# A change to a kernel

A Trainium2 kernel in raw Bass. Each change is traced through the code before it is run; then its result is given, and at the end why.

## The inputs

From the reference program:

~~~python
D_MODEL = 2048
BATCH = 1
SEQ = 256
DEPTH = 1
ATTN_WIDTH = D_MODEL // 2
ATTN_HEAD_DIM = 128
N_ATTN_HEADS = ATTN_WIDTH // ATTN_HEAD_DIM
SSM_WIDTH = D_MODEL - ATTN_WIDTH
SSM_HEAD_DIM = 64
N_SSM_HEADS = SSM_WIDTH // SSM_HEAD_DIM
N_SSM_GROUPS = 2
SSM_HEADS_PER_GROUP = N_SSM_HEADS // N_SSM_GROUPS
D_STATE = 128
SSM_CONV = 4
SSM_CHUNK = 256
SSM_CONV_CH = SSM_WIDTH + 2 * N_SSM_GROUPS * D_STATE
MOBA_BLOCK = 256
MOBA_TOPK = 3
MOBA_Q_CHUNK = 32
REL_BUCKETS = 32
REL_MAX_DIST = 128
FFN_DIM = 5632
FFN_CONV = 3
IN_COLS = 3 * ATTN_WIDTH + 2 * SSM_WIDTH + 2 * N_SSM_GROUPS * D_STATE + N_SSM_HEADS
EPS = 1e-6
GRID_W = 64
MEM_LEN = 256
NA_HEADS = 8
NA_HEAD_DIM = 128
NA_WIDTH = NA_HEADS * NA_HEAD_DIM
NA_ROWS_MAX = 8
NA_COLS = 16
MLA_HEADS = 8
MLA_Q_RANK = 512
MLA_KV_RANK = 256
MLA_NOPE_DIM = 128
MLA_ROPE_DIM = 64
MLA_V_DIM = 128
MLA_QK_DIM = MLA_NOPE_DIM + MLA_ROPE_DIM
MLA_WIDTH = MLA_HEADS * MLA_V_DIM
ROPE_THETA = 10000.0
Q_BLOCK = 128
X_HEADS = 4
def setup_inputs(seed=0):
    out = dict(first_inputs(seed))
    for name, value in second_inputs(seed + 1).items():
        if name != "x":
            out[name + "_2"] = value
    return out
def setup_inputs(seed=0):
    import zlib
    import numpy as np
    out = dict(_drawn_inputs(seed))
    spreads = {}
    factors = {'norm_mix_g': 2.761,
     'conv_ssm_b': 8.0,
     'd_skip': 4.111,
     'ssm_norm_g': 3.47,
     'norm_ffn_g': 3.278,
     'conv_ffn_b': 8.0,
     'ln_mix_2': 2.926,
     'q_norm_2': 8.0,
     'kv_norm_2': 4.916,
     'na_out_norm_2': 5.122,
     'mla_out_norm_2': 5.479,
     'ln_mem_2': 8.0,
     'mem_norm_2': 8.0,
     'ln_ffn_2': 5.037,
     'final_norm_2': 2.789}
    for name, (base, spread) in spreads.items():
        noise = np.random.default_rng([zlib.crc32(name.encode()), seed]).standard_normal(out[name].shape)
        drawn = base * np.exp(spread * noise) if base else spread * noise
        out[name] = __import__('jax').numpy.asarray(drawn.astype(out[name].dtype))
    for name, factor in factors.items():
        out[name] = (out[name] * factor).astype(out[name].dtype)
    return out
~~~

## The kernel

This version passes the check below. Parts that the changes do not touch are left out, as marked.

~~~python
from contextlib import ExitStack
import numpy as np
import concourse.bass as bass
from concourse import mybir
F32 = mybir.dt.float32
F32R = mybir.dt.float32r
I32 = mybir.dt.int32
ALU = mybir.AluOpType
ACT = mybir.ActivationFunctionType
AX_X = mybir.AxisListType.X
P = 128
D = 2048
S = 256
# ... lines 14 to 25 left out
REL = 512
GRID = 64
STREAM = [("xk", 16), ("xv", 16), ("xs", 8), ("dt", 1), ("bz", 12), ("qkv", 24), ("wb", 8), ("wa", 8), ("up", 88), ("down", 44),
# ... lines 29 to 35 left out
H0 = {k: 2 * v for k, v in T0.items()}
GROUPS = [("msum", 1), ("xk", 4), ("xv", 4), ("xs", 2), ("dt", 1), ("bz", 3), ("qkv", 6), ("wb", 4), ("wa", 4), ("up", 22), ("down", 2),
          ("wc", 2), ("wq", 2), ("krot", 1), ("wk", 8), ("uq", 3), ("rot", 1), ("ukv", 4), ("wa2", 6),
          ("wb2", 6), ("xq", 7), ("xo", 7), ("gu", 22), ("down2", 2)]
G0, _g = {}, 0
for _name, _n in GROUPS:
    G0[_name] = _g
# ... lines 43 to 60 left out
VEC = [("c", 16), ("b_ada", 96), ("mix_g", 16), ("attn_g", 8), ("ssm_g", 8), ("cs_w", 48),
       ("cs_b", 12), ("dskip", 8), ("ffn_g", 16), ("cf_b", 88), ("cf_w", 264),
# ... lines 63 to 116 left out
def block_program(nc, stream, ada, xT, memT, vecs, consts, onehot, relb, rpb_dram, fin_row, out, rel_small,
                  rel_dram, k_dram, v_dram):
    ctx = ExitStack()
    with ctx:
        def sb(name, shape, dt=F32):
            return ctx.enter_context(nc.sbuf_tensor(name, shape, dt))
        def sem(name):
            return ctx.enter_context(nc.semaphore(name))
# ... lines 125 to 157 left out
        bias = work[:, 0:1024].rearrange("p (r n) -> p r n", r=2)
# ... lines 159 to 161 left out
        conv = work[:, 0:2048].rearrange("p (r c t) -> p r c t", r=2, t=S)
# ... lines 163 to 165 left out
        ps = ctx.enter_context(nc.psum_tensor("ps", [P, 8, 512], F32))
# ... lines 167 to 172 left out
        row_a, row_b, row_c = rstd[:, 0:S], rstd[:, S:2 * S], rstd[:, 2 * S:3 * S]
        def part(k):
            return stage_v[:, k * S:(k + 1) * S]
        def part2(k):
            return scratch[:, k * S:(k + 1) * S]
        fin_ln = small[:, 48:64]
        fin_sq, fin_v, fin_u, fin_y = small[:, 48:56], small[:, 56:58], small[:, 58:60], small[:, 60:62]
        def res_tok(q):
            return res[:, 4 * q:4 * q + 4, :].rearrange("p (t c) n -> p t (c n)", t=2)
        def turned_quad(q):
            return ps[:, 4 + 2 * (q % 2):6 + 2 * (q % 2), :]
        def tok(i, t):
            return small[:, 40 + 4 * i + t:41 + 4 * i + t]
        def over_chunks(row, n):
            return row.unsqueeze(1).broadcast_to([P, n, S])
        def sq2(k, n=4):
            return sq[:, k % 2, 0:n * S].rearrange("p (c t) -> p c t", t=S)
        def tmp_of(k):
            return tmp[:, k % 2, :].rearrange("p (c t) -> p c t", t=S)
        def head_gain(h):
            return col("na_g", h) if h < 8 else col("mla_g", h - 8)
        def x_out():
            return ps[:, 6:8, :].rearrange("p b (c t) -> p (b c) t", t=S)
        def ffn_pair(p):
            return work[:, 2048 + p % 4 * 512:2560 + p % 4 * 512].rearrange("p (c t) -> p c t", t=S)
        def early(k):
            return arena[:, 10240 + k * S:10240 + (k + 1) * S]
        def ada_part(p):
            return ps[:, 4 + 2 * p:6 + 2 * p, :].rearrange("p b n -> p (b n)")
        def stage(g):
            return arena[:, g * 1024:(g + 1) * 1024]
        s_const, s_vec, first_landed = sem("s_const"), sem("s_vec"), sem("first_landed")
        s_res = [sem(f"s_res{q}") for q in range(4)]
        s_mem = [sem(f"s_mem{q}") for q in range(4)]
        raw_landed = [sem(f"raw_landed{i}") for i in range(RAW)]
        ada_landed = [sem(f"ada_landed{i}") for i in range(4)]
        hi_ready, lo_ready = sem("hi_ready"), sem("lo_ready")
        half_used = sem("half_used")
        evac = [sem("evac0"), sem("evac1")]
        evac_b = sem("evac_b")
        ones_ready = sem("ones_ready")
        ada_used, ada_summed, mod_ready = sem("ada_used"), sem("ada_summed"), sem("mod_ready")
        dve_step = sem("dve_step")
# ... lines 216 to 222 stand in the diff
        spill = [sem(f"spill{g}") for g in range(8)]
        reload_done, y_scaled = sem("reload_done"), sem("y_scaled")
        s_ready, max_ready, exp_done, p_ready = (sem("s_ready"), sem("max_ready"),
                                                 sem("exp_done"), sem("p_ready"))
        pt_ready, pt_copied, o_ready, o_evac = (sem("pt_ready"), sem("pt_copied"),
                                                sem("o_ready"), sem("o_evac"))
        c_ready = sem("c_ready")
        dt_exp, dt_done = sem("dt_exp"), sem("dt_done")
        dt_copied, dt_turned = sem("dt_copied"), sem("dt_turned")
        xt_ready, xt_copied, gram_ready, gram_masked = (sem("xt_ready"), sem("xt_copied"),
                                                        sem("gram_ready"), sem("gram_masked"))
        seg_ready, seg_summed, decay_ready, m_ready, y_ready, y_done = (
            sem("seg_ready"), sem("seg_summed"), sem("decay_ready"), sem("m_ready"),
            sem("y_ready"), sem("y_done"))
        rot_ready, rot_done = sem("rot_ready"), sem("rot_done")
        out_ready, out_scaled, out_own, s_out = sem("out_ready"), sem("out_scaled"), sem("out_own"), sem("s_out")
        s_gain, rt_ready, rt_copied = sem("s_gain"), sem("rt_ready"), sem("rt_copied")
        tok_done, last_y, fsq_ready, fin_ready = sem("tok_done"), sem("last_y"), sem("fsq_ready"), sem("fin_ready")
        sq2_ready, sq2_done = sem("sq2_ready"), sem("sq2_done")
        r_ready, r_summed, row_ready = sem("r_ready"), sem("r_summed"), sem("row_ready")
        tok_ps, tok_ready = sem("tok_ps"), sem("tok_ready")
        last_res, last_sq = sem("last_res"), sem("last_sq")
        wa_pair, log_ready, root_ready = sem("wa_pair"), sem("log_ready"), sem("root_ready")
        fs_ready, fh_ready, fl_ready = sem("fs_ready"), sem("fh_ready"), sem("fl_ready")
        xr_ready, mod_scaled = sem("xr_ready"), sem("mod_scaled")
        lc_ready, two_added = sem("lc_ready"), sem("two_added")
        fg_ready, hsq_ready, gs_ready = sem("fg_ready"), sem("hsq_ready"), sem("gs_ready")
        def col(name, i=0, n=1):
            return vec[:, V0[name] + i:V0[name] + i + n]
        def const(name, a=0, b=None):
            width = dict(CONST)[name]
            return con[:, C0[name] + a:C0[name] + (width if b is None else b)]
        def acc(G):
            return ps[:, 2 * (G % 2):2 * (G % 2) + 2, :].rearrange("p b (c t) -> p (b c) t", t=S)
        def acc_pair(G):
            return ps[:, 2 * (G % 2):2 * (G % 2) + 2, :].rearrange("p f (a t) -> p f a t", a=2)
        def acc_two(g):
            return ps[:, 4 * (g % 2):4 * (g % 2) + 4, :].rearrange("p c (a t) -> p c a t", t=S)
        def low_sums(g):
            return work[:, 2048 + g % 2 * 1024:3072 + g % 2 * 1024].rearrange("p (c t) -> p c t", t=S)
        def acc_tok(G):
            return ps[:, 2 * (G % 2):2 * (G % 2) + 2, :]
# ... lines 265 to 269 left out
        def head_out(u, chunks):
            if chunks == 1:
                return ps[:, 6 + u % 2:7 + u % 2, 0:S]
            return acc(u)[:, 0:chunks, :]
# ... lines 274 to 283 left out
        def _(sp):
            def stream_tile(t, first=False, i=None, step=4):
                if not first:
                    sp.wait_ge(lo_ready, 2 * t - 2 * RAW + 2 if i is None else i * 2 * step + (2 * t - 2 * RAW + 2))
                sp.dma_start(raw[:, t % RAW], stream[t if i is None else i * step + t])\
                  .then_inc(raw_landed[t % RAW], 16)
            def ada_row(n):
                if ADA_LAST[n] is not None:
# ... lines 292 to 371 left out
        def _(pool):
            pool.memset(ones[:, :], 1.0).then_inc(ones_ready, 1)
            def low_part(h, i=None):
                pool.wait_ge(hi_ready, h + 1 if i is None else i * 8 + (h + 1))
# ... lines 376 to 383 left out
        def _(act):
            def hi(h, base):
                n = base if h is None else h + base
                tile_slot = (base // 2) % 4
                count = 16 * (base // 8 + 1)
                if h is None and base == 0:
                    act.wait_ge(first_landed, 16)
                else:
                    act.wait_ge(raw_landed[tile_slot], count if h is None else h * 2 + count)
                if h is not None or base >= SLOTS:
                    act.wait_ge(half_used, n - SLOTS + 1)
                act.copy(w_hi[:, base % 4],
                         raw[:, tile_slot, (base % 2) * HALF:(base % 2 + 1) * HALF]).then_inc(hi_ready, 1)
            def his(base, n, h=None):
                for i in range(n):
                    hi(h, base + i)
            def group_done(halves):
                act.wait_ge(half_used, halves)
            def gained(dst, src, gain, n=4):
                for j in range(n):
                    ins = act.activation(dst[:, j, :], src[:, j, :], ACT.Copy, scale=gain(j))
                return ins
            def square2(k, src, n=4):
                if k >= 2:
                    act.wait_ge(sq2_done, k - 1)
                act.activation(sq2(k, n), src, ACT.Square).then_inc(sq2_ready, 1)
            def res_quad(q):
                return res[:, 4 * q:4 * q + 4, :]
            def operand(name, q, at, free):
                k = tmp_before(name) + q
                act.wait_ge(tmp_ready, k + 1)
                act.wait_ge(half_used, free)
                act.copy(a_hi[:, at:at + 4, :], tmp_of(k)).then_inc(ah_ready, 1)
            def load_bias(u, kind, h):
                slot = bias[:, u % 2, :]
                if kind == "moba":
                    for qt in range(2):
                        src = bass.AP(rel_dram.tensor, h * P * REL + S - 1 - P * qt, [[REL - 1, P], [1, seen(u, qt)]])
                        act.dma_start(slot[:, keys(u, qt)], src).then_inc(bias_landed[u % 2], 16)
                else:
                    act.dma_start(slot, rpb_dram[h]).then_inc(bias_landed[u % 2], 16)
            def exp_head(u):
                act.wait_ge(max_ready, u + 1)
                src = logit[:, u % 2, :] if u < 16 else ps[:, 4 + u % 2, :]
                for qt in range(2):
                    ins = act.activation(prob[:, u % 2, keys(u, qt)], src[:, keys(u, qt)],
                                         ACT.Exp, bias=small[:, 4 * (u % 2) + qt:4 * (u % 2) + qt + 1],
                                         scale=1.0 if u < 16 else 192 ** -0.5,
# ... lines 432 to 441 left out
            def head_operand(u, queries, at, gain, free):
# ... lines 443 to 445 left out
                act.wait_ge(half_used, free)
                act.activation(a_hi[:, at, :], o, ACT.Copy, scale=gain).then_inc(ah_ready, 1)
# ... lines 448 to 451 left out
            act.activation(small[:, 16:32], col("c", 0, 16), ACT.Silu).then_inc(c_ready, 1)
            memory = region(0, 16)
            his(0, 1)
            for q in range(4):
# ... lines 456 to 458 left out
                gained(tmp_of(q), memory[:, 4 * q:4 * q + 4, :], lambda j: col("mem_g", 4 * q + j)).then_inc(tmp_ready, 1)
# ... lines 460 to 468 left out
            def mix_operand(q):
# ... lines 470 to 472 left out
                for j in range(4):
                    c = 4 * q + j
                    ins = act.activation(t[:, j, :], t[:, j, :], ACT.Identity, bias=mod[:, 1, c:c + 1],
                                         scale=mod[:, 0, c:c + 1])
                ins.then_inc(tmp_ready, 1)
                operand("mix", q, 4 * q, 58 + 2 * q)
            for h in range(2, 64):
                hi(None, h + 3)
                if h == 3:
                    square2(2, memory[:, 8:12, :])
                if h == 4:
                    square2(3, memory[:, 12:16, :])
                if h == 6:
                    act.wait_ge(rel_row, 1)
                    act.dma_start(rel_small, tab_row).then_inc(scr_stored, 16)
                if h in (29, 31, 33, 35):
                    q = (29, 31, 33, 35).index(h)
                    act.wait_ge(s_res[q], 16)
                    square2(K0["mix"] + q, res_quad(q))
                if h in (44, 50, 57):
                    g = (44, 50, 57).index(h)
                    group_done(40 + 8 * g)
                    G = G0["xv"] + g
                    if g == 0:
                        act.wait_ge(tok_ready, 1)
                    st = stage(4 + g).rearrange("p (t n) -> p t n", t=2)
                    for t in range(2):
                        ins = act.activation(st[:, t, :], acc_tok(G)[:, t, :], ACT.Copy, scale=tok(0, t))
                    ins.then_inc(evac[G % 2], 1)
                    if g == 2:
                        spill_out(6)
                if h == 61:
                    act.wait_ge(mod_ready, 2)
                    act.wait_ge(mod_scaled, 1)
                    mix_operand(0)
                if h == 62:
                    mix_operand(1)
            group_done(64)
            G = G0["xv"] + 3
            st = stage(7).rearrange("p (t n) -> p t n", t=2)
            for t in range(2):
                ins = act.activation(st[:, t, :], acc_tok(G)[:, t, :], ACT.Copy, scale=tok(0, t))
            ins.then_inc(evac[G % 2], 1)
            mix_operand(2)
            his(67, 1)
            mix_operand(3)
            spill_out(7)
            for g in range(2):
                spill_out(g)
            hx, hb, hq = H0["xs"], H0["bz"], H0["qkv"]
            def rel_rows(j):
# ... lines 524 to 530 stand in the diff
            his(hx + 12, 1)
# ... lines 532 to 542 stand in the diff
            act.activation(dts[:, 3, 0:16], col("alog", 0, 16), ACT.Exp).then_inc(dt_exp, 1)
            his(hb + 16, 3)
            for j in range(2):
                group_done(hb + 16 + 8 * j)
                G = G0["bz"] + 1 + j
                if j == 0:
                    act.wait_ge(ada_used, ADA_Z)
                act.activation(z_r[:, 4 * j:4 * j + 4, :], acc(G), ACT.Silu).then_inc(evac[G % 2], 1)
                if j == 0:
                    his(hb + 19, 8)
            for g in (0, 1, 4, 5):
                act.wait_ge(spill[g], 16)
            def qkv_out(g):
                G = G0["qkv"] + g
                group_done(hq + 8 * g + 8)
                if g == 2:
                    act.wait_ge(spill[2], 16)
                    act.wait_ge(spill[3], 16)
                if g == 0:
                    act.wait_ge(ada_used, ADA_Q)
                if g < 4:
                    act.copy(region(0, 16)[:, 4 * g:4 * g + 4, :], acc(G)).then_inc(evac[G % 2], 1)
                else:
                    j = g - 4
                    act.copy(v_r[:, :, 512 * j:512 * j + 512], acc_tok(G)).then_inc(evac[G % 2], 1)
            def mixs_high(q):
                act.wait_ge(y_scaled, q + 1)
                act.wait_ge(half_used, hq + 46 + 2 * q)
                act.copy(a_hi[:, 8 + 4 * q:12 + 4 * q, :], z_r[:, 4 * q:4 * q + 4, :]).then_inc(ah_ready, 1)
            def beside(a, b):
                for h in range(a, b):
                    hi(None, h + 3)
                    if h in (hq + 5, hq + 7):
                        spill_out(2 + (h - hq - 5) // 2)
                    if h == hq + 9:
                        act.wait_ge(scr_stored, 16)
                    if h in (hq + 9, hq + 11, hq + 13, hq + 15):
                        rel_rows((h - hq - 9) // 2)
                    if h + 1 == H0["wb"]:
                        mixs_high(1)
                    if h + 2 == H0["wb"]:
                        mixs_high(0)
                    if h < H0["wb"] and (h + 1 - hq) % 8 == 0:
                        qkv_out((h - hq) // 8)
            def segment_in(h):
# ... lines 588 to 590 left out
                act.activation(r[:, 0:S], tri, ACT.Copy, scale=dts[:, 11, h:h + 1])
                act.activation(r[:, S:S + P], tri[:, 0:P], ACT.Copy, scale=dts[:, 11, 16 + h:17 + h])\
# ... lines 593 to 617 left out
            def moba_operand(u):
                head_operand(u, q_r[:, u, :], u, col("attn_g", u), hq + 41 + u // 2)
# ... lines 620 to 655 left out
            act.activation(row_b, ps[:, 4, 0:S], ACT.Ln, scale=1.0 / D, bias=small[:, 36:37]).then_inc(log_ready, 1)
            act.wait_ge(log_ready, 1)
            act.activation(row_a, row_b, ACT.Exp, scale=-0.5).then_inc(root_ready, 1)
            for c in range(16):
                act.wait_ge(fs_ready, c + 1)
                if c == 0:
                    act.wait_ge(half_used, hu)
                act.activation(a_hi[:, c, :], ffn_pair(c // 2)[:, c % 2, :], ACT.Identity, bias=mod[:, 4, c:c + 1])\
                   .then_inc(fh_ready, 1)
            his(hu + 4, 4)
            def ffn_silu(par, G, i=None):
                act.wait_ge(evac[G % 2], G // 2 + 1 if i is None else i + (G // 2 + 1))
                act.activation(conv[:, par, 0:2, :], conv[:, par, 0:2, :], ACT.Silu).then_inc(silu_ready, 1)
            def hidden_high(name, n):
# ... lines 670 to 675 left out
                act.wait_ge(half_used, H0[name] + (2 * n - 6 if n < 2 else 4 * (n - 1) + late))
# ... lines 677 to 691 left out
            def second_sums(name, g, i=None):
                halves = H0[name] + 8 * g + 8
                act.wait_ge(half_used, halves if i is None else i * 16 + halves)
                taken = g - 1 if name == "up" else 22 + g - 3
                if taken > 0:
                    act.wait_ge(two_added, taken if i is None else i * 2 + taken)
# ... lines 698 to 722 left out
            def fin_squares(q):
                square2(K0["lnmix"] + 2 * q, res_quad(q))
                act.wait_ge(sq2_ready, K0["lnmix"] + 2 * q + 1)
                gained(res_quad(q), res_quad(q), lambda j: col("fin_g", 4 * q + j)).then_inc(fg_ready, 1)
# ... lines 727 to 750 left out
            gained(ckv_r[:, 0:4, :], ckv_r[:, 0:4, :], lambda j: col("q_g", j)).then_inc(tmp_ready, 1)
# ... lines 752 to 755 left out
            gained(ckv_r[:, 4:6, :], ckv_r[:, 4:6, :], lambda j: col("kv_g", j), 2).then_inc(tmp_ready, 1)
# ... lines 757 to 765 left out
            def side(i):
                if i == 2:
                    act.wait_ge(tmp_ready, t_qkv + 1)
                    act.wait_ge(half_used, hw2 + 58)
                    act.copy(a_hi[:, 8:12, :], ckv_r[:, 0:4, :]).then_inc(ah_ready, 1)
                if i == 3:
                    act.wait_ge(tmp_ready, t_qkv + 2)
                    act.wait_ge(half_used, hw2 + 59)
                    act.copy(a_hi[:, 12:14, :], ckv_r[:, 4:6, :]).then_inc(ah_ready, 1)
                if i in (14, 15):
# ... lines 776 to 780 left out
                    for t in range(2):
                        ins = act.activation(v2_r[:, t, 512 * j:512 * j + 512], acc_tok(G)[:, t, :], ACT.Copy,
                                             scale=tok(1, t))
# ... lines 784 to 800 left out
            hb2, hx = H0["wb2"], H0["xq"]
# ... lines 802 to 809 left out
            def operand_of(name, q, from_, free, gain):
                residual_ready(from_)(q)
                with_gain(name, q, lambda j: col(gain, 4 * q + j))
# ... lines 813 to 820 left out
            for q in range(2, 4):
                operand_of("lnmem", q, "wb2", hx, "lnmem_g")
            his(hx + 4, 2)
            square2(K0["lnmem"] + 2, res_quad(2))
            his(hx + 6, 1)
            square2(K0["lnmem"] + 3, res_quad(3))
            his(hx + 7, 4)
            def exp_x(u):
                act.wait_ge(max_ready, u + 1)
                for qt in range(2):
                    ins = act.activation(prob[:, u % 2, qt * S:(qt + 1) * S], ps[:, 4, qt * S:(qt + 1) * S],
                                         ACT.Exp, bias=small[:, 4 * (u % 2) + qt:4 * (u % 2) + qt + 1],
                                         scale=512 ** -0.5,
# ... lines 834 to 838 left out
            def xo_high(q, src):
                act.wait_ge(half_used, hx + 29 + q)
                act.copy(a_hi[:, 4 * q:4 * q + 4, :], src).then_inc(ah_ready, 1)
            for x in range(4):
                h0 = hx + 8 * x + 8
# ... lines 844 to 860 left out
                else:
                    act.wait_ge(half_used, hx + 32)
# ... lines 863 to 867 left out
            def ffn_gain(q):
                residual_ready("xo")(q)
                with_gain("lnffn", q, lambda j: col("lnffn_g", 4 * q + j))
# ... lines 871 to 889 left out
            def gate_silu(par, g, i=None):
                act.wait_ge(gs_ready, g + 1 if i is None else i * 2 + (g + 1))
                act.activation(conv[:, par, 0:2, :], conv[:, par, 0:2, :], ACT.Silu).then_inc(silu_ready, 1)
# ... lines 893 to 906 left out
            def gate_two(g, i=None):
                h = None if i is None else i * 16
# ... lines 909 to 934 left out
            def fin2_scaled(t):
                act.wait_ge(fin_ready, t + 1)
                for q in range(2):
                    y = res_tok(q)[:, t, :]
                    act.activation(y, y, ACT.Copy, scale=fin_y[:, t:t + 1]).then_inc(out_scaled if q == 0 else out_own, 1)
# ... lines 940 to 952 left out
        def _(pe):
            def wait_half(h, i=None, step=0):
                pe.wait_ge(lo_ready, h + 1 if i is None else i * step + (h + 1))
            def wait_high(h, i=None, step=0):
                pe.wait_ge(hi_ready, h + 1 if i is None else i * step + (h + 1))
            def half_T(h, out4, c0, first, last, chunks=4, i=None, step=0):
# ... lines 959 to 961 left out
                for k in range(2):
                    for f in range(chunks):
                        o, w = out4[:, f, :], cols(k, f)
                        pe.matmul(o, w_hi[:, h % SLOTS, w], a_hi[:, c0 + k, :], start=first and k == 0 and f % 2 == 0,
# ... lines 966 to 973 left out
                mm.then_inc(half_used, 1)
            def half_chunks(h, g, c0, first, last, chunks_ready):
# ... lines 976 to 978 left out
                for k in range(2):
                    pe.wait_ge(fh_ready, chunks_ready + k)
                    for f in range(4):
                        pe.matmul(acc_two(g)[:, f, 0, :], w_hi[:, h % SLOTS, cols(k, f)], a_hi[:, c0 + k, :],
                                  start=first and k == 0, stop=False, skip_group_check=True)
# ... lines 984 to 992 left out
                mm.then_inc(half_used, 1)
            def half_two(h, g, c0, first, last, i=None, step=0, turned=0):
# ... lines 995 to 997 left out
                for k in range(2):
                    for f in range(4):
                        pe.matmul(acc_two(g + turned)[:, f], w_hi[:, h % SLOTS, cols(k, f)], a_both[:, c0 + k],
                                  start=first and k == 0, stop=False, skip_group_check=True)
# ... lines 1002 to 1006 left out
                mm.then_inc(half_used, 1)
            def half_pair(h, G, c0, first, last):
# ... lines 1009 to 1011 left out
                for k in range(4):
                    for f in range(2):
                        pe.matmul(acc_pair(G)[:, f], w_hi[:, h % SLOTS, cols(k, f)], a_both[:, c0 + k],
                                  start=first and k == 0, stop=False, skip_group_check=True)
# ... lines 1016 to 1020 left out
                mm.then_inc(half_used, 1)
# ... lines 1022 to 1027 left out
            def group_two(name, g, i=None):
                G, h0 = G0[name] + g, H0[name] + 8 * g
                n = G // 2
                pe.wait_ge(evac[G % 2], n if i is None else i + n)
                for s in range(8):
                    half_two(h0 + s, g, 2 * s, s == 0, s == 7, i, 16, int(name == "gu"))
            def half_N(h, out2, c0, first, last, i=None, step=0):
                wait_high(h, i, step)
                for k in range(2):
                    for t in range(2):
                        w, a = slice(k * 512, k * 512 + 512), slice(t * P, (t + 1) * P)
                        pe.matmul(out2[:, t, :], a_hi[:, c0 + k, a], w_hi[:, h % SLOTS, w],
                                  start=first and k == 0, stop=False, skip_group_check=True)
# ... lines 1041 to 1048 left out
                mm.then_inc(half_used, 1)
            def al_quad(k):
                pe.wait_ge(al_ready, k)
            def group(kind, G, h0, al=None, i=None, chunks=4):
                n = G // 2
                pe.wait_ge(evac[G % 2], n if i is None else i + n) if (i is not None or n) else None
                for s in range(8):
                    if al is not None and s % 2 == 0:
                        al_quad(al + s // 2 + 1)
                    if kind == "T":
                        half_T(h0 + s, acc(G), 2 * s, s == 0, s == 7, chunks, i, 16)
                    else:
                        half_N(h0 + s, acc_tok(G), 2 * s, s == 0, s == 7, i, 16)
            def groups(kind, name, a, b, al=None):
                G, h = G0[name], H0[name]
                if al is not None:
# ... lines 1065 to 1074 left out
            def half_of(kind, name, n, per=8, c0=0, al=None):
# ... lines 1076 to 1079 left out
                if al is not None and s % 2 == 0:
                    al_quad(al + s // 2 + 1)
                if kind == "T":
                    half_T(h, acc(G), c0 + 2 * s, s == 0, s == per - 1)
# ... lines 1084 to 1101 left out
            def transposed(src, o):
                for t in range(2):
                    mm = pe.transpose(o[:, t * P:(t + 1) * P], src[:, t * P:(t + 1) * P], ident)
# ... lines 1105 to 1130 left out
            groups("T", "xs", 0, 2, al=al_before("mix"))
# ... lines 1132 to 1142 left out
            mm.then_inc(half_used, 2)
# ... lines 1144 to 1149 left out
            for n in range(24):
# ... lines 1151 to 1154 left out
                half_of("T", "bz", n)
# ... lines 1156 to 1164 left out
            pe.wait_ge(silu_ready, 2)
# ... lines 1166 to 1174 left out
            pe.wait_ge(silu_ready, 3)
# ... lines 1176 to 1302 left out
            for p in range(2):
                for s in range(4):
# ... lines 1305 to 1307 left out
                    for k in range(2):
                        for f in range(2 * p, 2 * p + 2):
                            w = slice(k * 512 + f * P, k * 512 + (f + 1) * P)
                            o, c = acc(G)[:, f, :], 2 * s + k
# ... lines 1312 to 1317 left out
                    if p == 1:
                        mm.then_inc(half_used, 1)
# ... lines 1320 to 1351 left out
            def down(name, hs0):
# ... lines 1353 to 1355 left out
                def step(half, n, i, first, last):
                    par = n % 2
                    base_n = base + 4 * n
                    pe.wait_ge(hl_ready, hs0 + n + 1 if i is None else i * 2 + (hs0 + n + 1))
                    for s in range(4):
                        cg, kp = s // 2, s % 2
                        if first and kp == 0 and half == 0:
                            c = cg if name == "down" else 0
                            pe.wait_ge(evac[sets[c]], (G + c) // 2)
                        if first and kp == 0 and half == 1 and name == "down2":
                            pe.wait_ge(evac[sets[1]], (G + 1) // 2)
                        if first and s == 0 and half == 0 and name == "down":
                            pe.wait_ge(mod_ready, len(ADA_ORDER))
                        if first and kp == 0 and half == 1 and name == "down":
                            pe.wait_ge(evac[sets[cg]], (G + cg) // 2 + 1)
                        if name == "down":
                            half_two(base_n + s, cg, par * 4 + 2 * kp, first and kp == 0, last and kp == 1, i, 8)
                        else:
                            half_N(base_n + s, outs_tok[half][cg], par * 4 + 2 * kp, first and kp == 0,
# ... lines 1375 to 1423 left out
            def win2_half(n):
# ... lines 1425 to 1438 left out
                if g < 6:
                    half_T(h, acc(G), c0, s == 0, s == 7, 3 if g == 1 else 4)
                else:
                    half_N(h, acc_tok(G), c0, s == 0, s == 7)
            def rotate(name, G, chunks):
                pe.wait_ge(evac[G % 2], G // 2)
                for j, c in enumerate(chunks):
                    mm = pe.matmul(acc(G)[:, j, :], const("rot"), ckv_r[:, c, :], start=True, stop=True,
# ... lines 1447 to 1471 left out
            def side(i):
                for h in BESIDE2[i]:
# ... lines 1474 to 1479 left out
                    elif h < H0["ukv"]:
# ... lines 1481 to 1486 left out
                        half_T(h, acc(G), 8 + 2 * s, s == 0, s == 1)
                    elif h < H0["wa2"]:
# ... lines 1489 to 1493 left out
                        if n < 2:
                            half_T(h, acc(G), 12, True, True)
# ... lines 1496 to 1501 left out
            def mix_half(name, heads, n, c0):
# ... lines 1503 to 1511 left out
                half_T(h, acc(G), c0 + 2 * s, s == 0, s == 3)
# ... lines 1513 to 1632 left out
        def _(dve):
            linked = [0]
            def link(ins):
                linked[0] += 1
                ins.then_inc(dve_step, 1)
            def settle(extra=None):
                dve.wait_ge(dve_step, linked[0] if extra is None else extra + linked[0])
# ... lines 1640 to 1675 left out
            def ada_mod(s, bank=7, at=0):
                dve.wait_ge(ada_summed, s + 1)
                sl = ADA_ORDER[s]
                dve.tensor_tensor(mod[:, s, :], ps[:, bank, at:at + 16], col("b_ada", 16 * sl, 16), ALU.add)\
                   .then_inc(mod_ready, 1)
                dve.wait_ge(mod_ready, s + 1)
                if sl in (1, 4):
                    g = col("mix_g" if sl == 1 else "ffn_g", 0, 16)
# ... lines 1684 to 1706 left out
            def add_up(k, dst, n=4):
                dve.wait_ge(sq2_ready, k + 1)
                dve.tensor_reduce(dst, sq2(k, n).rearrange("p c t -> p t c"), AX_X, ALU.add).then_inc(sq2_done, 1)
# ... lines 1710 to 1712 left out
            def low(name, q, at, src):
                dve.wait_ge(ah_ready, al_before(name) + q + 1)
                dve.tensor_tensor(a_lo[:, at:at + 4, :], src, a_hi[:, at:at + 4, :].bitcast(F32),
# ... lines 1716 to 1725 left out
            def out_rows(dst, G, row, halves, n=4):
                dve.wait_ge(half_used, halves)
                dve.tensor_tensor(dst, acc(G)[:, 0:n, :], over_chunks(row, n), ALU.mult).then_inc(evac[G % 2], 1)
            def pair_rows(dst, G, row, halves):
                dve.wait_ge(half_used, halves)
                hi, lo = acc_pair(G)[:, :, 0, :], acc_pair(G)[:, :, 1, :]
                link(dve.tensor_tensor(dst, hi, over_chunks(row, 2), ALU.mult))
                link(dve.tensor_tensor(lo, lo, over_chunks(row, 2), ALU.mult))
                settle()
                dve.tensor_tensor(dst, lo, dst, ALU.add).then_inc(evac[G % 2], 1)
            def pair_residual(q, s, G, halves, row=None):
                dve.wait_ge(half_used, halves)
                hi, lo = acc_pair(G)[:, :, 0, :], acc_pair(G)[:, :, 1, :]
                r = res[:, 4 * q + 2 * s:4 * q + 2 * s + 2, :]
                if row is not None:
# ... lines 1741 to 1753 left out
            def front(u):
                dve.wait_ge(s_ready, u + 1)
                src = ps[:, 4 + u % 2, :]
                neg = small[:, 4 * (u % 2):4 * (u % 2) + 2]
                lo = keys(u, 0).start
                if u < 16:
                    b = bias[:, u % 2, :]
# ... lines 1761 to 1764 left out
                    link(dve.scalar_tensor_tensor(out=logit[:, u % 2, lo:512], in0=src[:, lo:512], scalar=HD ** -0.5,
                                                  in1=b[:, lo:512], op0=ALU.mult, op1=ALU.add))
                    settle()
                    src = logit[:, u % 2, :]
                if lo:
                    for qt in range(2):
                        ins = dve.tensor_reduce(neg[:, qt:qt + 1], src[:, keys(u, qt)], AX_X, ALU.max, negate=True)
                else:
                    ins = dve.tensor_reduce(neg, src.rearrange("p (q k) -> p q k", q=2), AX_X, ALU.max, negate=True)
# ... lines 1774 to 1776 left out
                    ins = dve.tensor_scalar(neg, neg, 192 ** -0.5, None, ALU.mult)
                ins.then_inc(max_ready, 1)
            def back(u):
                dve.wait_ge(exp_done, u + 1)
                r = small[:, 32 + 2 * (u % 2):34 + 2 * (u % 2)]
                link(dve.reciprocal(r, small[:, 8 + 4 * (u % 2):10 + 4 * (u % 2)]))
                settle()
                for qt in range(2):
                    o = prob[:, u % 2, keys(u, qt)]
                    ins = dve.tensor_scalar(o, o, r[:, qt:qt + 1], None, ALU.mult)
                ins.then_inc(p_ready, 1)
            def head_low(u, at, gain, n):
                dve.wait_ge(ah_ready, n)
                dve.scalar_tensor_tensor(out=a_lo[:, at, :], in0=ps[:, 6 + u % 2, 0:S], scalar=gain,
                                         in1=a_hi[:, at, :].bitcast(F32), op0=ALU.mult, op1=ALU.subtract)\
                   .then_inc(al_ready, 1)
            def heads_sum(n, src, dst):
                dve.wait_ge(hsq_ready, n)
                dve.tensor_reduce(dst, src.rearrange("p c t -> p t c"), AX_X, ALU.add).then_inc(r_ready, 1)
            def residual(q, src, halves, signal, gate=None):
                dve.wait_ge(half_used, halves)
                r = res[:, 4 * q:4 * q + 4, :]
                if gate is None:
                    ins = dve.tensor_tensor(r, src, r, ALU.add)
                else:
                    for j in range(4):
                        ins = dve.scalar_tensor_tensor(out=r[:, j, :], in0=src[:, j, :],
                                                       scalar=mod[:, gate, 4 * q + j:4 * q + j + 1],
                                                       in1=r[:, j, :], op0=ALU.mult, op1=ALU.add)
                ins.then_inc(signal, 1)
            def hidden_low(hs0, n):
                dve.wait_ge(hs_ready, hs0 + n + 1)
                quad, a = n % 11, (n % 2) * 4
                dve.tensor_tensor(a_lo[:, a:a + 4, :], hidden[:, 4 * quad:4 * quad + 4, :],
                                  a_hi[:, a:a + 4, :].bitcast(F32), ALU.subtract).then_inc(hl_ready, 1)
            def down(name, hs0, residual_of, between):
                for n in range(2, 22):
                    if n == 12:
                        for c in range(2):
                            G = G0[name] + c
                            residual_of(c, H0[name] + 42 + 2 * c, evac[G % 2])
                    hidden_low(hs0, n)
                    between(n)
# ... lines 1820 to 1832 stand in the diff
                        if shift < taps - 1:
                            link(ins)
                ins.then_inc(signal, 1)
# ... lines 1836 to 1845 stand in the diff
            dve.memset(small[:, 36:37], EPS)
            dve.wait_ge(s_vec, 16)
            dve.tensor_tensor(fin_ln, col("fin_g", 0, 16), col("lnmix_g", 0, 16), ALU.mult)
            dve.wait_ge(c_ready, 1)
            for q in range(4):
                low_of_ring("mem", q, 4 * q)
            add_up(0, early(0))
            add_up(1, early(1))
            ada_rows(2)
            dve.wait_ge(rel_ps, 1)
            settle()
            dve.tensor_copy(tab_row[:, 0:S], ps[0:8, 1, 0:S]).then_inc(rel_row, 1)
            add_up(2, early(2))
            add_up(3, early(3))
            parts_ready(3)
            ada_rows(4)
            v, u = ps[:, 7, 0:S], ps[:, 7, S:2 * S]
            means("mem", (v, D))
            root(v, u, row_c)
            dve.engine_nop().then_inc(row_ready, 1)
            def boundary(s):
                ada_mod(s)
                if s == 0:
                    tok_copy(0, 1)
            for h in range(7, 64):
                if h % 8 == 0 and h <= 32:
                    g = h // 8 - 1
                    G = G0["xk"] + g
                    st = stage(g).rearrange("p (c t) -> p c t", t=S)
                    out_rows(st, G, row_c, h)
                if h in (30, 32, 34, 36):
                    q = (h - 30) // 2
                    add_up(K0["mix"] + q, early(q))
                    if q == 3:
                        parts_ready(7)
                if h == 40:
                    boundary(0)
                if h == 43:
                    means("mix", (ps[:, 6, 0:S], D))
                    root(ps[:, 6, 0:S], ps[:, 6, S:2 * S], row_a)
                if h == 62:
                    boundary(1)
                ada_rows(rows_by(h))
# ... lines 1889 to 1898 left out
            hx, hb, hq, hw, ha = H0["xs"], H0["bz"], H0["qkv"], H0["wb"], H0["wa"]
# ... lines 1900 to 1902 left out
            rows_to(hx + 5)
            conv_ssm("xs", 0, 0, 0)
            rows_to(hx + 11)
            conv_ssm("xs", 1, 1, 1)
            G = G0["dt"]
            dve.wait_ge(half_used, H0["dt"] + 2)
            dve.tensor_copy(dt_row, acc_tok(G)[0:16, 0, 0:S]).then_inc(dt_copied, 1)
            rows_to(hb + 3)
            dve.wait_ge(dt_turned, 1)
            for t in range(2):
                ins = dve.tensor_tensor(dts[:, 0, 16 * t:16 * t + 16], acc_tok(G)[:, 1, 16 * t:16 * t + 16],
                                        col("dtb", 0, 16), ALU.add)
# ... lines 1915 to 1918 left out
            rows_to(hb + 5)
            conv_ssm("bz", 0, 2, 0)
            rows_to(hb + 15)
# ... lines 1922 to 1955 left out
            rows_to(hb + 23)
# ... lines 1957 to 1972 left out
            def gate_y(c):
                dve.wait_ge(y_ready, 2 * c + 2)
                o = head_state(c)
                link(dve.scalar_tensor_tensor(out=o, in0=xs_r[:, c, :], scalar=col("dskip", c), in1=o,
# ... lines 1977 to 1997 left out
            for c in range(8):
                g = c // 4
                ins = dve.scalar_tensor_tensor(out=z_r[:, c, :], in0=z_r[:, c, :], scalar=col("ssm_g", c),
# ... lines 2001 to 2003 left out
            def moba_low(u):
                head_low(u, u, col("attn_g", u), moba_at(u) + 1)
            def mixs_low(q):
                low("mixs", q, 8 + 4 * q, z_r[:, 4 * q:4 * q + 4, :])
            def residual_part(name, q, gate):
                G = G0[name] + q
                residual(q, acc(G), H0[name] + 4 * q + 4, evac[G % 2], gate)
# ... lines 2011 to 2040 left out
            def wa_out(q, a, b):
# ... lines 2042 to 2044 left out
                else:
                    dve.wait_ge(half_used, ha + 4 * q + 4)
                for j in range(a, b):
                    o = acc(G)[:, j, :]
# ... lines 2049 to 2052 left out
                return dve.tensor_tensor(res_quad(q)[:, a:b, :], acc(G)[:, a:b, :], res_quad(q)[:, a:b, :], ALU.add)
# ... lines 2054 to 2098 left out
            def both_sums(g, n, i=None, turned=0):
                dve.wait_ge(lc_ready, n + 1 if i is None else i * 2 + (n + 1))
                o = acc_two(g + turned)[:, :, 0, :]
                dve.tensor_tensor(o, o, low_sums(g), ALU.add).then_inc(two_added, 1)
                dve.wait_ge(two_added, n + 1 if i is None else i * 2 + (n + 1))
            def up_conv(g, i=None, extra=None):
                G = G0["up"] + g
                both_sums(g, g, i)
                if g >= 2:
                    dve.wait_ge(hid_ready, g - 1 if i is None else i * 2 + (g - 1))
                def column(name, n, k):
                    if i is None:
                        return col(name, n)
                    return vec[:, bass.ds(i * k + (V0[name] + n), 1)]
                convolve(conv[:, g % 2], acc_two(g)[:, :, 0, :], lambda c, t: column("cf_w", 12 * g + 3 * c + t, 24),
                         lambda c: column("cf_b", 4 * g + c, 8), 3, evac[G % 2], extra)
            def up_gate(g, i=None):
                base = 3 + g + 1
                dve.wait_ge(silu_ready, base if i is None else i * 2 + base)
                o = hidden[:, 2 * g:2 * g + 2, :] if i is None else hidden[:, bass.ds(i * 4 + 2 * g, 2), :]
                dve.tensor_tensor(o, conv[:, g % 2, 0:2, :], conv[:, g % 2, 2:4, :], ALU.mult)\
# ... lines 2120 to 2136 left out
            def up_turn(g0, i=None):
                for g in range(g0, g0 + 2):
                    up_conv(g, i, None if i is None else i * PER_TURN)
# ... lines 2140 to 2158 left out
            def residual_row(q, src, halves, signal, count, row):
                dve.wait_ge(half_used, halves)
                t = scratch.rearrange("p (c t) -> p c t", t=S)
                link(dve.tensor_tensor(t, src, over_chunks(row, 4), ALU.mult))
                settle()
                dve.tensor_tensor(res_quad(q), res_quad(q), t, ALU.add).then_inc(signal, 1)
                dve.wait_ge(signal, count)
# ... lines 2166 to 2174 left out
            def gated_out(q, halves, signal):
                dve.wait_ge(half_used, halves)
# ... lines 2177 to 2186 left out
                ins.then_inc(signal, 1)
# ... lines 2188 to 2216 left out
            def win2_out(dst, g):
                for s in range(2):
                    pair_rows(dst[:, 2 * s:2 * s + 2, :], win2_pair(g, s), row_a, hw2 + 8 * g + 4 * s + 4)
            win2_out(q_r[:, 0:4, :], 2)
            def rotated(n, G, chunks):
                sc = scratch[:, 0:chunks * S].rearrange("p (c t) -> p c t", t=S)
                dve.wait_ge(rot_ready, n)
                dve.tensor_tensor(sc, acc(G)[:, 0:chunks, :], over_chunks(const("sin"), chunks), ALU.mult)\
# ... lines 2225 to 2236 left out
            def turned_in_banks(n, G, chunks):
# ... lines 2238 to 2241 left out
                o = acc(G)[:, 0:chunks, :]
# ... lines 2243 to 2256 left out
            def out_tok(dst, G, i, halves):
                dve.wait_ge(half_used, halves)
                for t in range(2):
                    ins = dve.tensor_scalar(dst[:, t, :], acc_tok(G)[:, t, :], tok(i, t), None, ALU.mult)
                ins.then_inc(evac[G % 2], 1)
            out_tok(v_r[:, :, 0:512], win2_group(6), 0, hw2 + 56)
            hq2, hk2, ha2, hb2, hx = H0["uq"], H0["ukv"], H0["wa2"], H0["wb2"], H0["xq"]
            def mix_out(name, g, row):
                G = G0[name] + g
                residual_row(g, acc(G), H0[name] + 4 * g + 4, evac[G % 2], G // 2 + 1, row)
# ... lines 2267 to 2339 left out
            def xo_low(q, src):
                low("xo", q, 4 * q, src)
            def xq_pair(x, s):
                pair_rows(qx_r[:, 4 * x + 2 * s:4 * x + 2 * s + 2, :], pair_group("xq", x, s), row_c,
                          hx + 8 * x + 4 * s + 4)
            for x in range(4):
                u = 24 + x
                if x == 0:
                    out_rows(qx_r[:, 0:4, :], G0["xq"], row_c, hx + 8)
# ... lines 2349 to 2371 left out
            residual(0, acc(G), ho + 8, evac[G % 2])
# ... lines 2373 to 2391 left out
            def gu_sums(g):
                return acc(G0["gu"] + g) if g < 2 else acc_two(g + 1)[:, :, 0, :]
            def gate_rows(g, i=None):
                if g < 2:
                    dve.wait_ge(half_used, hg + 8 * g + 8)
                else:
                    both_sums(g, 22 + g - 2, i, 1)
                dve.tensor_tensor(conv[:, g % 2, 0:2, :], gu_sums(g)[:, 0:2, :], over_chunks(row_a, 2), ALU.mult)\
                   .then_inc(gs_ready, 1)
            def swiglu(g, i=None):
                G, base = G0["gu"] + g, 25 + g + 1
                dve.wait_ge(silu_ready, base if i is None else i * 2 + base)
                o = hidden[:, 2 * g:2 * g + 2, :] if i is None else hidden[:, bass.ds(i * 4 + 2 * g, 2), :]
                dve.tensor_tensor(o, gu_sums(g)[:, 2:4, :], conv[:, g % 2, 0:2, :], ALU.mult)\
# ... lines 2406 to 2420 left out
            def token_out(q, halves, signal):
                dve.wait_ge(half_used, halves)
                for t in range(2):
                    ins = token_residual(q, t, ps[:, 4 + 2 * q:6 + 2 * q, :])
                ins.then_inc(signal, 1)
# ... lines 2426 to 2482 left out
def _in_pairs(w, first=0, last=None):
    w = [w[:, 512 * g:512 * g + 512] for g in range(w.shape[1] // 512)]
    last = len(w) if last is None else last
    return np.concatenate([_tiles(c, 256, 8) if first <= g < last else _tiles(c) for g, c in enumerate(w)])
# ... lines 2487 to 2491 left out
    both = np.stack([gate.reshape(k, -1, 256), value.reshape(k, -1, 256)], axis=2)
# ... lines 2493 to 2498 left out
    after = (p[:, None] > p[None, :]).astype(np.float32)
# ... lines 2500 to 2526 left out
def _layout(a):
# ... lines 2528 to 2554 left out
    parts = {"c": _cols(a["c"][0]), "b_ada": _cols(a["b_ada"][0]), "mix_g": _cols(a["norm_mix_g"][0]),
             "attn_g": _cols(a["attn_norm_g"][0]), "ssm_g": _cols(a["ssm_norm_g"][0]), "cs_w": csw,
             "cs_b": _cols(a["conv_ssm_b"][0]), "dskip": _cols(np.repeat(a["d_skip"][0], 64)),
# ... lines 2558 to 2586 left out
~~~

## The check

Each version is built for the chip and then run in the instruction-level simulator with its race detector on. The run must end, and the outputs must be finite and agree with the reference within bounds. A version can fail by a data race, a semaphore race, a deadlock, NaN or inf, wrong values, a read of memory that it has not written, or a refusal by the build. The simulator fills memory that was never written with NaN and refuses most reads of bytes that still belong to an earlier tile. The race detector takes semaphore waits and drains, with what follows from them, as order. Queue order serves between TensorE's matmuls and transposes, except in the row-tile case below; on another engine it does not order a compute instruction's write after an earlier compute instruction's read, whatever the distance. It also counts as data races, when nothing orders them, two engines on one PSUM bank and 32-partition quadrant, reads included; two matmuls from different row tiles of one tiling mode into one bank and quadrant; and two Pool instructions in which different Q7 cores both read or both write the same 16 partitions, the cores being counted from each operand's start partition. A wait on an engine's compute instruction covers its earlier compute instructions. Most reads of SBUF or PSUM bytes last written under another tensor's name are refused, padding included.

## Change 1, to the kernel above

~~~diff
--- before.py
+++ after.py
@@ -216,7 +216,7 @@
         fold_ready, dts_ready, zsq_ready = sem("fold_ready"), sem("dts_ready"), sem("zsq_ready")
         tmp_ready, ah_ready, al_ready = sem("tmp_ready"), sem("ah_ready"), sem("al_ready")
         hid_ready, hs_ready, hl_ready = sem("hid_ready"), sem("hs_ready"), sem("hl_ready")
-        silu_ready = sem("silu_ready")
+        silu_ready, tap_ready = sem("silu_ready"), sem("tap_ready")
         scr_stored, rel_landed = sem("scr_stored"), sem("rel_landed")
         rel_ps, rel_row = sem("rel_ps"), sem("rel_row")
         bias_landed = [sem("bias_landed0"), sem("bias_landed1")]
@@ -524,7 +524,15 @@
                 dst = bass.AP(rel_dram.tensor, 2 * j * P * REL, [[REL, P], [P * REL, 2], [1, REL]])
                 src = bass.AP(rel_small.tensor, 2 * j * REL, [[0, P], [REL, 2], [1, REL]])
                 act.dma_start(dst, src).then_inc(scr_stored, 16)
-            his(hx + 4, 8)
+            def first_taps(name, g, j, par):
+                act.wait_ge(half_used, H0[name] + 8 * g + 8)
+                for c in range(4):
+                    act.activation(conv[:, par, c, :], acc(G0[name] + g)[:, c, :], ACT.Identity,
+                                   scale=col("cs_w", 4 * (4 * j + c) + 3), bias=col("cs_b", 4 * j + c))\
+                       .then_inc(tap_ready, 1)
+            his(hx + 4, 7)
+            first_taps("xs", 0, 0, 0)
+            his(hx + 11, 1)
             def conv_silu(G, dst, par):
                 act.wait_ge(evac[G % 2], G // 2 + 1)
                 act.activation(dst, conv[:, par], ACT.Silu).then_inc(silu_ready, 1)
@@ -532,11 +540,15 @@
             for g in range(6, 8):
                 act.wait_ge(spill[g], 16)
             conv_silu(G0["xs"], xs_r[:, 0:4, :], 0)
-            his(hx + 13, 8)
+            his(hx + 13, 6)
+            first_taps("xs", 1, 1, 1)
+            his(hx + 19, 2)
             conv_silu(G0["xs"] + 1, xs_r[:, 4:8, :], 1)
             for g in range(4, 6):
                 spill_out(g)
-            his(hb + 3, 13)
+            his(hb + 3, 8)
+            first_taps("bz", 0, 2, 0)
+            his(hb + 11, 5)
             conv_silu(G0["bz"], bc_r[:, :, :], 0)
             act.wait_ge(dt_done, 1)
             act.activation(dts[:, 2, :], dts[:, 1, :], ACT.Exp)
@@ -1820,13 +1832,17 @@
                 for c in range(2):
                     if name == "down":
                         residual_of(2 + c, H0[name] + 86 + 2 * c, evac_b)
-            def convolve(dst, src, w, b, taps, signal, extra=None):
-                for c in range(4):
-                    link(dve.tensor_scalar(dst[:, c, :], src[:, c, :], w(c, taps - 1), b(c), ALU.mult,
-                                           ALU.add))
+            def convolve(dst, src, w, b, taps, signal, extra=None, first=None):
+                if first is None:
+                    for c in range(4):
+                        link(dve.tensor_scalar(dst[:, c, :], src[:, c, :], w(c, taps - 1), b(c), ALU.mult,
+                                               ALU.add))
                 for shift in range(1, taps):
-                    settle(extra)
+                    if first is None or shift > 1:
+                        settle(extra)
                     for c in range(4):
+                        if first is not None and shift == 1:
+                            dve.wait_ge(tap_ready, first + c + 1)
                         ins = dve.scalar_tensor_tensor(out=dst[:, c, shift:S], in0=src[:, c, 0:S - shift],
                                                        scalar=w(c, taps - 1 - shift),
                                                        in1=dst[:, c, shift:S], op0=ALU.mult, op1=ALU.add)
@@ -1836,10 +1852,8 @@
             def conv_ssm(name, g, j, par):
                 G = G0[name] + g
                 dve.wait_ge(half_used, H0[name] + 8 * g + 8)
-                if j == 2:
-                    dve.wait_ge(silu_ready, 1)
                 convolve(conv[:, par], acc(G), lambda c, t: col("cs_w", 4 * (4 * j + c) + t),
-                         lambda c: col("cs_b", 4 * j + c), 4, evac[G % 2])
+                         lambda c: col("cs_b", 4 * j + c), 4, evac[G % 2], first=4 * j)
             G = G0["msum"]
             dve.engine_nop().then_inc(evac[G % 2], 1)
             link(dve.memset(tab_row[:, S:REL], MASKED))
~~~

### Trace

1. The diff, hunk by hunk.
 - Hunk 1 adds the semaphore `tap_ready`.
 - Hunk 2 (Activation) adds `first_taps(name, g, j, par)`. It waits on `half_used`, reads the PSUM chunks `acc(G0[name] + g)[:, c, :]`, writes `conv[:, par, c, :]` in SBUF, reads `cs_w` and `cs_b` columns, and adds 1 to `tap_ready` per chunk. `his(hx + 4, 8)` becomes 7, the taps of xs 0, then 1.
 - Hunk 3 splits `his(hx + 13, 8)` into 6 and 2 around the taps of xs 1, and `his(hb + 3, 13)` into 8 and 5 around the taps of bz 0, which use slot `par` = 0.
 - Hunk 4 (Vector) gives `convolve` the argument `first`. With it the four `tensor_scalar` are skipped, the settle before shift 1 is skipped, and each chunk of shift 1 waits on `tap_ready`.
 - Hunk 5 removes `dve.wait_ge(silu_ready, 1)` for `j == 2` and passes `first=4 * j`.

2. `tap_ready` counts. The three calls of `first_taps` follow one another on Activation, with j = 0, 1, 2. The increments give 1..4, 5..8, 9..12. The Vector waits are `first + c + 1` with `first=4 * j`: 1..4 for xs 0, 5..8 for xs 1, 9..12 for bz 0. One engine increments and each threshold is met by exactly one instruction. The counts agree.

3. Half numbering. For xs 0 the old `his(hx + 4, 8)` covered hx+4..hx+11. The new pair covers hx+4..hx+10, then hx+11. For xs 1, hx+13..hx+18 then hx+19, hx+20. For bz, hb+3..hb+10 then hb+11..hb+15. No half is lost or repeated.

4. Could the new waits block for ever? `first_taps("xs", 0, ...)` waits for `half_used` >= hx+8, so the PE must consume half hx+7. Activation has already issued up to hx+10, so that half is available. For xs 1 the wait is hx+16, with halves up to hx+18 issued. For bz it is hb+8, with halves up to hb+10 issued. The Vector side waits on taps that come before Activation's `conv_silu` wait for `evac`, so there is no cycle between these two. The ada work between them is partly left out. No deadlock is seen in the printed lines.

5. Operand legality. The tap is an Activation Identity with `[P, 1]` scale and bias, a PSUM source and an SBUF destination. The Trainium skill's ScalarE page gives `func(scale * in + bias)` with per-partition pointers. The arithmetic is `src * w(c, 3) + b(c)`, with weight column `4 * (4 * j + c) + 3`, the same as `w(c, taps - 1)` for taps = 4. The values match the removed `tensor_scalar`.

6. Which PSUM banks do the new reads touch? `acc(G)` is `ps[:, 2 * (G % 2):2 * (G % 2) + 2, :]` rearranged `"p b (c t) -> p (b c) t"` with t = S = 256. A bank has 512 fp32, so chunks 0 and 1 share bank 2*(G%2), and chunks 2 and 3 share the next one. All 128 partitions are read, so all four quadrants are touched.

7. Run of xs 0 on both engines. Activation after `half_used` >= hx+8:
 - tap c=0 reads bank b, `tap_ready` 1;
 - tap c=1 reads bank b, `tap_ready` 2;
 - tap c=2 reads bank b+1, `tap_ready` 3;
 - tap c=3 reads bank b+1, `tap_ready` 4.
 No wait stands between them.
 Vector after the same `half_used` value, at shift 1:
 - c=0 waits `dve.wait_ge(tap_ready, 1)`, then reads `src[:, 0, 0:255]` in bank b;
 - c=1 waits for 2 and reads bank b;
 - c=2 waits for 3 and reads bank b+1;
 - c=3 waits for 4 and reads bank b+1.
 Question: is Vector's c=0 read ordered against Activation's tap c=1 read of the same bank? `tap_ready` >= 1 shows only that tap 0 finished. Tap 1 does not wait for Vector, and Vector's c=0 does not wait for tap 1. Neither direction has an edge.

8. Do reads against reads matter? The Trainium skill's PSUM page says that two different engines in one bank and 32-partition quadrant collide, ScalarE read with VectorE read included, and also at disjoint columns. The check counts it too, reads included. The pair in step 7 is therefore a bank conflict. The same holds for Vector c=2, which waits for 3, against Activation tap c=3 in bank b+1. Vector c=1 has waited for tap 1, so its own read of bank b is sound. xs 1 (thresholds 5 and 7) and bz 0 (9 and 11) repeat the pattern.

9. Could some earlier Vector wait order all four taps? In `conv_ssm` the only wait before `convolve` is `dve.wait_ge(half_used, H0[name] + 8 * g + 8)`. For xs 0 that counts PE halves up to hx+7, whose high parts Activation issued before the taps. `settle` is skipped at shift 1 and concerns only `dve_step`. Nothing covers taps 1..3. The old code had Vector alone reading these banks until `evac`, and `conv_silu` reads only SBUF `conv`.

10. Reuse of `conv[:, 0]`. The removed `silu_ready` wait ordered Vector's write for bz 0 after Activation's `conv_silu` of xs 0 had read the slot. Now Activation's tap for bz 0 is the first writer, after its own earlier read `act.activation(dst, conv[:, par], ACT.Silu)`. Queue order on that engine does not order a write after an earlier read in this check. Activation waits in between on `half_used` and `evac`, but whether any of them carries silu 1 depends on lines left out: the printed PE waits `silu_ready` 2 and 3 stand after the bz loop. This is a second possible race, left open.

11. Chunk data flow SBUF-side: shift 1 rewrites `dst[:, c, 1:256]` after the tap of that chunk through `tap_ready`. Shifts 2 and 3 use `settle`, and `link` still counts shift 1, because 1 < taps - 1. `evac` is signalled by the last shift-3 instruction, after all the taps were waited for, so the PE's next use of the banks also follows Activation's reads. These close.

12. Weighing. Numbers, counts and values hold. The fault met first is at xs group 0: Vector's chunk 0 at `tap_ready` >= 1 beside Activation's tap of chunk 1 in the same PSUM bank, on all quadrants, with no ordering edge on any schedule. The possible write-after-read on `conv[:, 0]` ranks second and comes later. The forecast is a data race through a PSUM bank conflict.

Verdict before the run: it fails with a data race (chance of passing: 4 in 100).

### Result

The version failed with a data race.

~~~text
PsumBankConflict: PSUM bank conflict (core 0): DVE READ(ps) and the earlier Activation READ(ps) both use PSUM bank 2, partitions 0-31, and nothing orders them: the earlier instruction is Activation instruction #143 and engine DVE is only synchronized with Activation instructions through #142.
Prior Instruction I-1372 : ACT Activation out=[dt.float32@work_set+256:[[4096, 128], [1, 256]]] in=[dt.float32@ps_set+1280:[[4096, 128], [1, 256]], dt.float32@vec_set+193:[[714, 128], [1, 1]], dt.float32@vec_set+151:[[714, 128], [1, 1]], 0] func=ActivationFunctionType.Identity  update:S[tap_ready]++1
Current Instruction I-16160 : DVE TensorScalarPtr wait:S[tap_ready]>=1 out=[dt.float32@work_set+1:[[4096, 128], [1, 255]]] in=[dt.float32@ps_set+1024:[[4096, 128], [1, 255]], dt.float32@vec_set+146:[[714, 128], [1, 1]], dt.float32@work_set+1:[[4096, 128], [1, 255]]] op0=AluOpType.mult reverse0=False op1=AluOpType.add reverse1=False apply_transpose=False is_tensor_scalar_addr=False is_scalar_tensor_tensor=True is_tensor_tensor_scan=False negate_second_output=False  update:S[dve_step]++1
~~~

## Trying a fix

Steps 7 and 8 found it: Activation instruction #143, at `ps` offset 1280, is tap 1; Vector, synchronized through #142 by `tap_ready` >= 1, reads offset 1024 in bank 2. Each wait must cover its bank's tap pair. Step 10's open reuse of `conv[:, 0]` gets its own `silu_ready` wait.

~~~diff
--- before.py
+++ after.py
@@ -548,4 +548,5 @@
                 spill_out(g)
             his(hb + 3, 8)
+            act.wait_ge(silu_ready, 1)
             first_taps("bz", 0, 2, 0)
             his(hb + 11, 5)
@@ -1843,5 +1844,5 @@
                     for c in range(4):
                         if first is not None and shift == 1:
-                            dve.wait_ge(tap_ready, first + c + 1)
+                            dve.wait_ge(tap_ready, first + c // 2 * 2 + 2)
                         ins = dve.scalar_tensor_tensor(out=dst[:, c, shift:S], in0=src[:, c, 0:S - shift],
                                                        scalar=w(c, taps - 1 - shift),
~~~

The thresholds become 2, 2, 4, 4 above `first`, so Vector enters a bank only after both of its taps; Activation is then in the other bank or finished. The last tap reaches 4, 8 and 12, so no wait exceeds the count. The wait for `silu_ready` 1 follows the instruction that raises it and adds no cycle. Left-out users of `work` near slot 1, or a left-out dependence around the bz halves, remain the main risk. Chance of passing: 88 in 100.

The patched version passed the check.

The pass confirms thresholds 2, 2, 4, 4 for each group: the patch cures the bank conflict, for the simulator's check, as it was not run on a chip. It gives up the overlap of Vector's chunk 0 with tap 1 and of chunk 2 with tap 3, and keeps the moved taps. The `silu_ready` wait was not tested alone, but the printed lines already give its order. Vector's waits on `tap_ready` for xs 1 name taps that stand after Activation's `conv_silu` of xs 0, so they cover it. Vector then signals `evac` for xs 1, and Activation waits for that in `conv_silu` of xs 1, before the taps of bz 0.

## Why change 1 failed

The deciding rule is in the Trainium skill's PSUM page: two engines on one bank and 32-partition quadrant need an ordering edge, reads included.

Before the change, Vector alone read these banks from its `half_used` wait until its `evac` increment, and `conv_silu` read only SBUF, so no second reader needed an edge.

A chip would be exposed too: the page reports that overlapping ScalarE and VectorE reads of one bank and quadrant raise `PSUM_COLLISION` and mostly return wrong data. Whether this pair overlaps in time was not measured.

The trace in hindsight. The forecast was right. Step 7 decided it by laying Vector's wait for 1 beside tap 1 in the same bank, and step 8 supplied the rule that reads count; both hold. Step 10 is false where it says that the order of the reuse of `conv[:, 0]` depends on left-out lines, and so is step 12 where it ranks that reuse as a possible second race. The `evac` wait for xs 1 carries the order through Vector's `tap_ready` waits, so the patch's `silu_ready` wait is redundant.

To carry over. When a second engine starts reading PSUM that another engine reads chunk by chunk, check the handoff per bank and quadrant, not per chunk: each access of one engine there must be ordered before or after each access of the other, even where both sides only read and the columns differ.
